# A change to a kernel

A Trainium2 kernel in Tile. Each change is traced through the code before it is run; then its result is given, and at the end why.

## The inputs

From the reference program:

~~~python
D_MODEL = 1024
BATCH = 1
SEQ = 2048
DEPTH = 2
CHUNK = 64
PLE_DIM = 256
N_A = DEPTH // 2
N_B = DEPTH - N_A
POOL_WINDOWS = (2, 4, 8, 16)
N_POOL_GROUPS = len(POOL_WINDOWS)
POOL_GROUP_DIM = D_MODEL // N_POOL_GROUPS
POOL_WMAX = max(POOL_WINDOWS)
SB_HEADS = 16
SB_HEAD_DIM = D_MODEL // SB_HEADS
SB_SCALE = SB_HEAD_DIM ** -0.5
Q_BLOCK = 128
EPS = 1e-6
kernel_name = "yoco_pool_stickbreaking_hybrid"
_drawn_inputs = setup_inputs
def setup_inputs(seed: int = 0) -> dict:
    key = jax.random.key(seed)
    ks = jax.random.split(key, 20)
    D, C = D_MODEL, POOL_GROUP_DIM
    f32 = jnp.float32
    def nrm(k, shape, fan_in, gain=1.0):
        return jax.random.normal(k, shape, f32) * (gain * fan_in ** -0.5)
    def gain(k, shape):
        return 1.0 + 0.05 * jax.random.normal(k, shape, f32)
    return {
        "x": jax.random.normal(ks[0], (BATCH, SEQ, D), f32),
        "p": jax.random.normal(ks[1], (DEPTH, BATCH, SEQ, PLE_DIM), f32),
        "a_norm": gain(ks[2], (N_A, D)),
        "a_w_in": nrm(ks[3], (N_A, D, 2 * D), D),
        "a_w_group": nrm(ks[4], (N_A, N_POOL_GROUPS, C, C), C),
        "a_scale": gain(ks[5], (N_A, D)),
        "a_w_out": nrm(ks[6], (N_A, D, D), D, 0.5),
        "kv_norm": gain(ks[7], (D,)),
        "w_kv": nrm(ks[8], (D, 2 * D), D),
        "k_norm": gain(ks[9], (SB_HEAD_DIM,)),
        "b_norm": gain(ks[10], (N_B, D)),
        "b_w_in": nrm(ks[11], (N_B, D, 2 * D), D),
        "b_q_norm": gain(ks[12], (N_B, SB_HEAD_DIM)),
        "b_w_out": nrm(ks[13], (N_B, D, D), D, 0.5),
        "ple_w": nrm(ks[14], (DEPTH, PLE_DIM, D), PLE_DIM, 0.5),
        "ple_gate_w": nrm(ks[15], (DEPTH, D, D), D),
    }
def setup_inputs(seed=0):
    import zlib
    import numpy as np
    out = dict(_drawn_inputs(seed))
    spreads = {}
    factors = {'a_norm': 3.169,
     'a_scale': 4.426,
     'kv_norm': 6.002,
     'k_norm': 8.0,
     'b_norm': 5.954,
     'b_q_norm': 8.0}
    for name, (base, spread) in spreads.items():
        noise = np.random.default_rng([zlib.crc32(name.encode()), seed]).standard_normal(out[name].shape)
        drawn = base * np.exp(spread * noise) if base else spread * noise
        out[name] = __import__('jax').numpy.asarray(drawn.astype(out[name].dtype))
    for name, factor in factors.items():
        out[name] = (out[name] * factor).astype(out[name].dtype)
    return out
~~~

## The kernel

This version passes the check below. Parts that the changes do not touch are left out, as marked.

~~~python
from contextlib import ExitStack
import concourse.bass as bass
import concourse.tile as tile
from concourse import mybir
from concourse._compat import with_exitstack
from concourse.masks import make_identity
F32 = mybir.dt.float32
F32R = mybir.dt.float32r
AF = mybir.ActivationFunctionType
ALU = mybir.AluOpType
AX = mybir.AxisListType
P = 128
D = 1024
S = 2048
KT = D // P
NH = 16
HD = 64
PLE = 256
W5 = 512
NSUB = S // W5
EPS = 1e-6
WIN = (2, 4, 8, 16)
STEPS = 22
HALO = 16
def f(ap):
    return ap.bitcast(F32)
@with_exitstack
def trunk_kernel(ctx, tc, x, xt, pt0, wut, cols, heads, zin, grp, aout, agate, aple,
                 bq, kv, bz, bout, bgate, bple, outt):
    nc = tc.nc
    V, A, G, T = nc.vector, nc.scalar, nc.gpsimd, nc.tensor
    cp = ctx.enter_context(tc.tile_pool(name="cp", bufs=1))
    dram = ctx.enter_context(tc.tile_pool(name="dram", bufs=1, space=bass.MemoryType.DRAM))
    ident = cp.tile([P, P], F32, name="ident")
    make_identity(nc, ident)
    ones = cp.tile([P, 1], F32, name="ones")
    V.memset(ones, 1.0)
    neghalf = cp.tile([P, 8], F32, name="neghalf")
    V.memset(neghalf, -0.5)
    rcnt = cp.tile([P, 4, HALO], F32, name="rcnt")
# ... lines 41 to 44 left out
    g_a = cp.tile([P, KT], F32, name="g_a")
    gains = cp.tile([P, 3 * KT], F32, name="gains")
    g_s, g_b, g_kv = (gains[:, i * KT : (i + 1) * KT] for i in range(3))
    gqk = cp.tile([P, 1], F32, name="gqk")
    r2all = cp.tile([P, NSUB, 4], F32, name="r2all")
    r2s = [r2all[:, s, :] for s in range(NSUB)]
    x2d = [[dram.tile([P, W5], F32, name=f"x2d{s}_{o}") for o in range(KT)] for s in range(NSUB)]
    x2p = [[dram.tile([P, 2, W5], F32, name=f"x2p{s}_{o}") for o in range(KT)] for s in range(NSUB - 1)]
    zd = [[dram.tile([P, W5], F32, name=f"zd{s}_{o}") for o in range(KT)] for s in range(NSUB)]
    qd = [[dram.tile([P, 2, W5], F32, name=f"qd{s}_{m}") for m in range(NH // 2)] for s in range(NSUB)]
    kd = [[dram.tile([P, 2, W5], F32, name=f"kd{s}_{m}") for m in range(NH // 2)] for s in range(NSUB)]
    vd = [[dram.tile([8, P, 4, P], F32, name=f"vd{s}_{b}") for b in range(2)] for s in range(NSUB)]
    ve = [[dram.tile([4, W5], F32, name=f"ve{s}_{b}") for b in range(2)] for s in range(NSUB)]
    wod = [dram.tile([P, 2, 2, 4, P], F32, name=f"wod{o}") for o in range(KT)]
    wgd = [dram.tile([P, 2, 2, 4, P], F32, name=f"wgd{o}") for o in range(KT)]
    wzd = [dram.tile([P, 2, 2, 4, P], F32, name=f"wzd{o}") for o in range(KT)]
    wld = [dram.tile([P, 2, 2, P], F32, name=f"wld{o}") for o in range(KT)]
    def rsqrt_mean(out_ap, ss, n, pool, tag):
        w = ss.shape[-1]
        ms = pool.tile([P, w], F32, tag=tag + "ms", name="ms")
        G.tensor_scalar(out=ms, in0=ss, scalar1=1.0 / n, scalar2=EPS, op0=ALU.mult, op1=ALU.add)
        G.tensor_tensor(out=out_ap, in0=ms, in1=neghalf[:, 0:w], op=ALU.pow)
    state = {"w": 0, "first": True, "raw": 0, "u": 0, "d": 0, "pin": True, "mid": None}
    split_once = {}
    pend = []
    def queue(**io_):
        ins = nc.sync.dma_start(**io_)
        if state["pin"]:
            tc.keep_in_program_order(ins)
        return ins
    def stored_late():
        now, pend[:] = list(pend), []
        for fn in now:
            fn()
    class Weights:
        def __init__(self, src, kts, c0, n, gain=None, kept=None, stay=lambda ins: ins, first=None):
            self.src, self.c0, self.n, self.gain, self.kept, self.stay = src, c0, n, gain, kept, stay
            self.kk = min(W5 // n, kts)
            self.units, self.raws, self.first = [], {}, first
            self.k0s = list(range(0, kts, self.kk))
        def part(self, half):
            return self.k0s if len(self.k0s) <= 4 and not half else self.k0s[4 * half : 4 * half + 4]
        def reread(self):
            if (self.kept, self.c0, 0) in split_once and not self.units:
                for k0 in self.part(0):
                    state["u"] += 1
                    self.units.append(wp[state["u"] % 2].tile([P, 2, self.kk, self.n], F32R, tag="wpair", name="wpair"))
                    queue(out=f(self.units[-1]), in_=split_once[self.kept, self.c0, k0])
        def fetch(self, half=0):
            for k0 in self.part(half):
                if (self.kept, self.c0, k0) in split_once:
                    continue
                state["raw"] += 1
                if state["raw"] % 3:
                    raw = io.tile([P, self.kk, self.n], F32, tag="io", name="wraw")
                else:
                    raw = wraw.tile([P, self.kk, self.n], F32, tag="wraw", name="wraw")
                queue(out=raw, in_=self.src[self.c0 // self.n, k0 // self.kk])
                self.raws[k0] = raw
        def convert(self, half=0):
            kk, n, gain, kept, c0 = self.kk, self.n, self.gain, self.kept, self.c0
            if self.first and not half:
                self.first()
            self.reread()
            for k0 in self.part(half):
                if (kept, c0, k0) in split_once:
                    continue
                state["u"] += 1
                pr = wp[state["u"] % 2].tile([P, 2, kk, n], F32R, tag="wpair", name="wpair")
                self.units.append(pr)
                raw = self.raws.pop(k0)
                if gain is None:
                    self.stay(A.copy(out=pr[:, 0], in_=raw))
                    state["w"] += 1
                    (G if state["w"] % 3 else V).tensor_tensor(out=pr[:, 1], in0=raw, in1=f(pr[:, 0]), op=ALU.subtract)
                else:
                    for j in range(kk):
                        g = gain[:, k0 + j : k0 + j + 1]
                        A.activation(out=pr[:, 0, j], in_=raw[:, j], func=AF.Identity, scale=g)
                        V.scalar_tensor_tensor(out=pr[:, 1, j], in0=raw[:, j], scalar=g, in1=f(pr[:, 0, j]),
                                               op0=ALU.mult, op1=ALU.subtract)
                if kept is not None:
                    d = split_once[kept, c0, k0] = dram.tile([P, 2, kk, n], F32, name=f"{kept}_{c0}_{k0}")
                    pend.append(lambda d=d, pr=pr: queue(out=d, in_=f(pr)))
    def wst(units, kt, hl, c0, n=P):
        kk = units[0].shape[2]
        return units[kt // kk][:, hl, kt % kk, c0 : c0 + n]
    def product(pss_, units, acts, c0s, order=None, beside=(), begin=True, end=True):
        beside = iter(beside)
        order = order or range(len(acts))
        for kt in order:
            for ps, c0 in zip(pss_, c0s):
                T.matmul(ps, wst(units, kt, 0, c0), acts[kt][:, 0], start=(begin and kt == order[0]), stop=False)
                T.matmul(ps, wst(units, kt, 0, c0), acts[kt][:, 1], start=False, stop=False)
                T.matmul(ps, wst(units, kt, 1, c0), acts[kt][:, 0], start=False,
                         stop=(end and kt == order[-1]))
            next(beside, None)
            if kt == order[2 % len(order)]:
                stored_late()
            if kt == order[-1] and state["mid"]:
                state.pop("mid")()
                state["mid"] = None
        for _ in beside:
            pass
    io = ctx.enter_context(tc.tile_pool(name="io", bufs=10))
    act = ctx.enter_context(tc.tile_pool(name="act", bufs=18))
    wboth = ctx.enter_context(tc.tile_pool(name="wboth", bufs=6))
    psboth = ctx.enter_context(tc.tile_pool(name="psboth", bufs=2, space=bass.MemoryType.PSUM))
    def pair(nm):
        return act.tile([P, 2, W5], F32R, tag="act", name=nm)
    def load_q(c, h):
        qa = io.tile([P, W5], F32R, tag="io", name="qa")
        qb = io.tile([P, W5], F32R, tag="io", name="qb")
        rows = qd[c][h // 2][h % 2 * HD : (h % 2 + 1) * HD]
        for l in range(2):
            nc.sync.dma_start(out=f(qa)[l * HD : (l + 1) * HD], in_=rows[:, l])
            nc.sync.dma_start(out=f(qb)[(1 - l) * HD : (2 - l) * HD], in_=rows[:, l])
        return qa, qb
    def load_k(kc, h):
        kk = io.tile([P, W5], F32R, tag="io", name="kk")
        rows = kd[kc][h // 2][h % 2 * HD : (h % 2 + 1) * HD]
        for l in range(2):
            nc.sync.dma_start(out=f(kk)[l * HD : (l + 1) * HD], in_=rows[:, l])
        return kk
    def load_v(kc, h):
        vv = io.tile([P, 4, P], F32R, tag="io", name="vv")
        nc.sync.dma_start(out=f(vv), in_=vd[kc][h // 8][h % 8])
        return vv
    def stored(src):
        units = []
        for u in [src[:, 0], src[:, 1]] if len(src.shape) == 5 else [src]:
            pr = wboth.tile([P, 2, u.shape[2], P], F32R, tag="wpair", name="wpair")
            nc.sync.dma_start(out=f(pr), in_=u)
            units.append(pr)
        return units
    early = {"v": [], "s": []}
    with ExitStack() as st:
        wraw = st.enter_context(tc.tile_pool(name="wraw", bufs=3))
        wpair = st.enter_context(tc.tile_pool(name="wpair", bufs=6))
        wp = (wpair, wboth)
        t2 = st.enter_context(tc.tile_pool(name="t2", bufs=2))
        psd = st.enter_context(tc.tile_pool(name="psd", bufs=4, space=bass.MemoryType.PSUM))
        pst = st.enter_context(tc.tile_pool(name="pst", bufs=2, space=bass.MemoryType.PSUM))
        def dense():
            state["d"] += 1
            return (psd if state["d"] % 3 else psboth).tile([P, W5], F32, tag="psd", name="psd")
        def turned():
            return pst.tile([P, 4, P], F32, tag="pst", name="pst")
        def tmp(nm):
            return t2.tile([P, W5], F32, tag="tmp", name=nm, bufs=8)
        hp = st.enter_context(tc.tile_pool(name="hp", bufs=1))
        halo = [[hp.tile([P, HALO], F32, name=f"halo{o}_{i}") for i in range(2)] for o in range(KT)]
        for o in range(KT):
            V.memset(halo[o][0], 0.0)
        def bcast(r, nm, rb=None):
            ps = turned()
            for j in range(4):
                ins = T.transpose(ps[:, j, :], r[:, j : j + 1].to_broadcast([P, P]), ident)
                if j == 0:
                    tc.keep_in_program_order(ins)
            if rb is None:
                rb = t2.tile([P, W5], F32, tag="rb", name="rb" + nm, bufs=1)
            A.copy(out=rb, in_=ps.rearrange("q j t -> q (j t)"))
            return rb
        def split(pr, src, lo):
            A.copy(out=pr[:, 0], in_=src)
            lo.tensor_tensor(out=pr[:, 1], in0=src, in1=f(pr[:, 0]), op=ALU.subtract)
        lag = []
        late = []
        def settle():
            while late:
                late.pop(0)()
        chunk = [{"zs": {}, "m": {}, "fold": {}} for _ in range(NSUB)]
        def load_x(s, q):
            xs = chunk[s].setdefault("xs", [])
            for o in (2 * q, 2 * q + 1):
                xin = io.tile([P, W5], F32, tag="io", name="xin")
                where = dict(out=xin, in_=xt[o * P : (o + 1) * P, s * W5 : (s + 1) * W5])
                if s or o:
                    queue(**where)
                else:
                    tc.keep_in_program_order(nc.scalar.dma_start(**where))
                xs.append(xin)
        def load_tokens(s, q):
            xn = f(pair("xn")).rearrange("q e n -> q (e n)")
            t0 = s * W5 + q * P
            queue(out=xn, in_=x[0, t0 : t0 + P, :])
            chunk[s].setdefault("xn", []).append(xn)
        def prep(s):
            stay = (lambda ins: ins) if s else tc.keep_in_program_order
            xs, col = chunk[s]["xs"], chunk[s].setdefault("x", [])
            parts = t2.tile([P, 4], F32, tag="parts", name="parts")
            def squares(q):
                xn = chunk[s]["xn"][q]
                stay(A.activation(out=xn, in_=xn, func=AF.Square, accum_out=parts[:, q : q + 1]))
            def norm():
                r = t2.tile([P, 4], F32, tag="rx", name="rx")
                rsqrt_mean(r, parts, D, t2, "x")
                chunk[s]["r"] = r
            def summed():
                acc = chunk[0].pop("acc0")
                ps = turned()
                for j in range(4):
                    T.matmul(ps[:, 0, j : j + 1], acc[:, j * P : (j + 1) * P], ones, start=True, stop=True)
                A.copy(out=parts, in_=ps[:, 0, 0:4])
                norm()
            if not s:
                chunk[0]["summed"] = summed
            for o in range(KT):
                if not s and o % 2 == 0:
                    first_weights(o // 2)
                pr = pair("xp")
                stay(A.copy(out=pr[:, 0], in_=xs[o]))
                stay(V.tensor_tensor(out=pr[:, 1], in0=xs[o], in1=f(pr[:, 0]), op=ALU.subtract))
                col.append(pr)
                if s and o % 2:
                    squares(o // 2)
                if s and o == KT - 1:
                    norm()
                yield
            if s:
                return
            for o in range(KT):
                sq = tmp("sqx")
                stay(A.activation(out=sq, in_=xs[o], func=AF.Square))
                if o:
                    V.tensor_tensor(out=acc, in0=acc, in1=sq, op=ALU.add)
                else:
                    acc = sq
                if o % 4 == 3:
                    yield
            chunk[0]["acc0"] = acc
        wz0 = {"raw": [], "pair": []}
        def load_first(g):
            wz0["c0"] = D + g * 256
            for q in range(4):
                raw = (wraw if q < 3 else io).tile([P, 2, 256], F32, tag="wraw" if q < 3 else "io", name="wraw")
                queue(out=raw, in_=zin[4 + g, q])
                wz0["raw"].append(raw)
                load_x(0, q)
                if not q:
                    tc.keep_in_program_order(nc.scalar.dma_start(out=g_a, in_=cols[:, 0:KT]))
                    load_gains()
        def first_weights(q):
            raw = wz0["raw"][q]
            state["u"] += 1
            pr = wp[state["u"] % 2].tile([P, 2, 2, 256], F32R, tag="wpair", name="wpair")
            for j in range(2):
                ga = g_a[:, 2 * q + j : 2 * q + j + 1]
                tc.keep_in_program_order(
                    A.activation(out=pr[:, 0, j], in_=raw[:, j], func=AF.Identity, scale=ga))
                V.scalar_tensor_tensor(out=pr[:, 1, j], in0=raw[:, j], scalar=ga, in1=f(pr[:, 0, j]),
                                       op0=ALU.mult, op1=ALU.subtract)
            wz0["pair"].append(pr)
            def store():
                d = split_once["wi", wz0["c0"], 2 * q] = dram.tile([P, 2, 2, 256], F32, name=f"wz0_{q}")
                queue(out=d, in_=f(pr))
            late.append(store)
        def first_beside():
            raws, wg = chunk[0]["fold"].pop(3)
            lead, folded = prep(0), fold(3, raws, wg)
            next(lead)
            next(lead)
            def behind():
                for kt in range(KT):
                    next(lead, None)
                    if kt == 7:
                        for _ in lead:
                            pass
                    if kt == 4:
                        maps[3].convert()
                        wg.extend(maps[3].units)
                    if kt > 2:
                        next(folded, None)
                    yield
                yield from folded
            return behind()
        def load_fold(g):
            raws = []
            wg = []
            if g < 3:
                maps[g] = Weights(grp[g], 2, 0, 256)
                maps[g].fetch()
                maps[g].convert()
                wg += maps[g].units
            for ct in range(2):
                raw = f(pair("uraw")).rearrange("q e n -> q (e n)")
                c0 = g * 256 + ct * P
                queue(out=raw, in_=wut[c0 : c0 + P, :])
                raws.append(raw)
            return raws, wg
        def fold(g, raws, wg):
            units = chunk[0].setdefault("wu", {})[g] = []
            wts = []
            stay = tc.keep_in_program_order if g == 3 else lambda ins: ins
            def across(i):
                wt = pair("wt")
                src = raws[i % 2][:, i // 2 * W5 : (i // 2 + 1) * W5]
                stay(A.copy(out=wt[:, 0], in_=src))
                stay(V.tensor_tensor(out=wt[:, 1], in0=src, in1=f(wt[:, 0]), op=ALU.subtract))
                wts.append(wt)
            def mapped(i):
                ps = dense()
                for e in range(2):
                    n = 0
                    for ct in range(2):
                        ks = slice((i % 2 * 2 + e) * P, (i % 2 * 2 + e + 1) * P)
                        for wh, gh in ((0, 0), (0, 1), (1, 0)):
                            T.matmul(ps[:, e * 256 : (e + 1) * 256], wts[i // 2 * 2 + ct][:, wh, ks], wg[0][:, gh, ct, :],
                                     start=(n == 0), stop=(n == 5))
                            n += 1
                state["u"] += 1
                pr = wp[state["u"] % 2].tile([P, 2, 2, 256], F32R, tag="wpair", name="wpair")
                for e in range(2):
                    ga = g_a[:, 2 * i + e : 2 * i + e + 1]
                    stay(A.activation(out=pr[:, 0, e], in_=ps[:, e * 256 : (e + 1) * 256], func=AF.Identity, scale=ga))
                    stay(V.scalar_tensor_tensor(out=pr[:, 1, e], in0=ps[:, e * 256 : (e + 1) * 256], scalar=ga,
                                                in1=f(pr[:, 0, e]), op0=ALU.mult, op1=ALU.subtract))
                units.append(pr)
                d = split_once["wi", g * 256, 2 * i] = dram.tile([P, 2, 2, 256], F32, name=f"wu_{g}_{i}")
                pend.append(lambda: queue(out=d, in_=f(pr)))
            for i in range(4):
                across(i)
                yield
            for i in range(4):
                mapped(i)
                yield
        def run_z(s, g, wz):
            ck = chunk[s]
            if s:
                beside = ()
            elif g == 3:
                beside = first_beside()
                wz = wz0["pair"]
            else:
                beside = fold(g, *ck["fold"].pop(g))
            pss2 = [dense(), dense()]
            product(pss2, wz, ck["x"], (0, P), range(KT), beside)
            settle()
            if not s and g == 3:
                ck["z3"] = pss2
                return
            if "rb" not in ck:
                ck["rb"] = bcast(ck["r"], "x")
            gate_of(ck, g, pss2)
        def gate_of(ck, g, pss2):
            zs = []
            for k in range(2):
                zr, sg = tmp("zr"), tmp("sg")
                V.tensor_tensor(out=zr, in0=pss2[k], in1=ck["rb"], op=ALU.mult)
                A.activation(out=sg, in_=zr, func=AF.Sigmoid)
                G.tensor_tensor(out=zr, in0=zr, in1=sg, op=ALU.mult)
                zs.append(zr)
            ck["zs"][g] = zs
        def run_u(s, g, wu):
            ck, win = chunk[s], WIN[g]
            pss2 = [dense(), dense()]
            product(pss2, wu or ck["wu"].pop(g), ck["x"], (0, P))
            if "z3" in ck:
                ck.pop("summed")()
                ck["rb"] = bcast(ck["r"], "x")
                gate_of(ck, g, ck.pop("z3"))
            for k in range(2):
                o = 2 * g + k
                ub = t2.tile([P, HALO + W5], F32, tag="ub", name="ub", bufs=2)
                G.tensor_copy(out=ub[:, 0:HALO], in_=halo[o][s % 2])
                V.tensor_tensor(out=ub[:, HALO:], in0=pss2[k], in1=ck["rb"], op=ALU.mult)
                G.tensor_copy(out=halo[o][(s + 1) % 2], in_=ub[:, W5 : W5 + HALO])
                cur, lo, sh = ub, 0, 1
                while sh < win:
                    nx = t2.tile([P, HALO + W5], F32, tag="us", name="us", bufs=2)
                    lo += sh
                    (G if sh in (2, 4) else V).tensor_tensor(
                        out=nx[:, lo:], in0=cur[:, lo:], in1=cur[:, lo - sh : HALO + W5 - sh], op=ALU.add)
                    cur, sh = nx, sh * 2
                po = tmp("po")
                V.scalar_tensor_tensor(out=po, in0=cur[:, HALO:], scalar=1.0 / win, in1=ub[:, HALO:],
                                       op0=ALU.mult, op1=ALU.subtract)
                if s == 0:
                    t0 = t2.tile([P, HALO], F32, tag="t0", name="t0", bufs=1)
                    V.tensor_tensor(out=t0, in0=cur[:, HALO : 2 * HALO], in1=rcnt[:, g], op=ALU.mult)
                    V.tensor_tensor(out=po[:, 0:HALO], in0=t0, in1=ub[:, HALO : 2 * HALO], op=ALU.subtract)
                V.scalar_tensor_tensor(out=po, in0=po, scalar=g_s[:, o : o + 1], in1=ck["zs"][g][k],
                                       op0=ALU.mult, op1=ALU.mult)
                pr = ck["m"][o] = pair("mp")
                if g:
                    late.append(lambda pr=pr, po=po: split(pr, po, G))
                else:
                    split(pr, po, V)
        def whole(prs, nm):
            ts = []
            for pr in prs:
                ts.append(tmp(nm))
                G.tensor_tensor(out=ts[-1], in0=f(pr[:, 0]), in1=f(pr[:, 1]), op=ALU.add)
            return ts
        def run_o(s, b, wo):
# ... lines 441 to 453 left out
            residual(s, ts, pss2)
        def residual(s, ts, pss2):
            ck = chunk[s]
            for t, ps in zip(ts, pss2):
                V.tensor_tensor(out=t, in0=ps, in1=t, op=ALU.add)
            for t in ts:
                pr = pair("x1")
                split(pr, t, V)
                ck.setdefault("x1", []).append(pr)
        def load_p(s):
            col = []
            for k in range(2):
                pin = io.tile([P, W5], F32, tag="io", name="pin")
                queue(out=pin, in_=pt0[0, k * P : (k + 1) * P, s * W5 : (s + 1) * W5])
                pr = pair("ple")
                split(pr, pin, V)
                col.append(pr)
            chunk[s]["p"] = col
        def run_g(s, b, wg, wl):
# ... lines 473 to 493 left out
            for k in range(2):
# ... lines 495 to 497 left out
                if o:
                    na = t2.tile([P, W5], F32, tag="acc", name="acc")
# ... lines 500 to 502 left out
        def run_kvq(s, kind, b, ws):
            ck = chunk[s]
            for j0 in (0, 2):
# ... lines 506 to 521 left out
                if "r2" not in ck:
# ... lines 523 to 526 left out
                    ss = t2.tile([P, 4], F32, tag="ssx", name="ss2")
# ... lines 528 to 546 left out
        def token_major(s, kind, b, j, ps):
# ... lines 548 to 550 left out
            if kind == "v":
# ... lines 552 to 554 left out
                else:
                    vr = t2.tile([P, 8, HD], F32, tag="tmp", name="vr", bufs=8)
                    vs = t2.tile([P, 8, HD], F32, tag="qn", name="vs", bufs=5)
# ... lines 558 to 561 left out
                start(out=ve[s][b][j : j + 1], in_=vr.rearrange("q h d -> q (h d)")[P - 1 : P])
                def shifted(stay=lambda ins: ins):
                    for lo, hi in ((0, 112), (112, P - 1)):
                        stay(start(out=vs[lo + 1 : hi + 1], in_=vr[lo:hi]))
                    if j:
                        stay(start(out=vs[0:1], in_=prev[P - 1 : P]))
                    elif s:
                        stay(start(out=vs[0:1].rearrange("q h d -> q (h d)"), in_=ve[s - 1][b][3:4]))
                    else:
                        V.memset(vs[0:1], 0.0)
# ... lines 572 to 577 left out
        def differences(s, b, j, vr, vs):
            if s == NSUB - 1 and b:
                stay = tc.keep_in_program_order
                vv = pair("vv").rearrange("q e (g n) -> q (e g) n", n=2 * HD).rearrange("q h (e d) -> q h e d", d=HD)
            else:
                stay = lambda ins: ins
                vv = t2.tile([P, 8, 2, HD], F32R, tag="t4", name="vv", bufs=4)
            stay(G.tensor_tensor(out=vs, in0=vs, in1=vr, op=ALU.subtract))
            stay(A.copy(out=vv[:, :, 0, :], in_=vs))
            stay(V.tensor_tensor(out=vv[:, :, 1, :], in0=vs, in1=f(vv[:, :, 0, :]), op=ALU.subtract))
            stay(queue(
                out=vd[s][b][:, :, j, :].rearrange("h q n -> q h n"), in_=f(vv).rearrange("q h e d -> q h (e d)")))
        def keyed(s, kind, b, j, ps8, rj):
            qs = t2.tile([P, 8, HD], F32, tag="tmp", name="qs", bufs=8)
            A.activation(out=qs, in_=ps8, func=AF.Identity, scale=rj)
            sq = t2.tile([P, 8, HD], F32, tag="tmp", name="sqq", bufs=8)
            A.activation(out=sq, in_=qs, func=AF.Square)
            ss = t2.tile([P, 8], F32, tag="ssq", name="ssq")
            V.tensor_reduce(out=ss, in_=sq, op=ALU.add, axis=AX.X)
            rq = t2.tile([P, 8], F32, tag="rq", name="rq")
            rsqrt_mean(rq, ss, HD, t2, "q")
            return lambda: normed(s, kind, b, j, qs, rq)
        def normed(s, kind, b, j, qs, rq):
            qn = t2.tile([P, 8, HD], F32, tag="qn", name="qn", bufs=5)
            tc.keep_in_program_order(
                V.tensor_tensor(out=qn, in0=qs, in1=rq.unsqueeze(2).to_broadcast([P, 8, HD]), op=ALU.mult))
            rows = chunk[s].setdefault((kind, b), [])
            rows.append(qn)
            if j < 3:
                return
            def finish(m):
                pt = turned()
                for i in range(4):
                    ins = T.transpose(pt[:, i, :], rows[i][:, 2 * m : 2 * m + 2, :].rearrange("q h d -> q (h d)"), ident)
                    if i == 0:
                        tc.keep_in_program_order(ins)
                pt = pt.rearrange("q j t -> q (j t)")
                hl = t2.tile([P, 2, W5], F32R, tag="t4", name="hl", bufs=4)
                if kind == "k":
                    split(hl, pt, V)
                else:
                    A.activation(out=hl[:, 0], in_=pt, func=AF.Identity, scale=gqk)
                    V.scalar_tensor_tensor(out=hl[:, 1], in0=pt, scalar=gqk, in1=f(hl[:, 0]),
                                           op0=ALU.mult, op1=ALU.subtract)
                queue(out=(kd if kind == "k" else qd)[s][4 * b + m], in_=f(hl))
            for m in range(4):
                lag.append(lambda m=m: finish(m))
        def load_gains():
            nc.scalar.dma_start(out=gains, in_=cols[:, KT:])
            gs = t2.tile([P, 2], F32, tag="gs", name="gs", bufs=1)
            nc.scalar.dma_start(out=gs, in_=heads)
            V.scalar_tensor_tensor(out=gqk, in0=gs[:, 1:2], scalar=HD ** -0.5, in1=gs[:, 0:1],
                                   op0=ALU.mult, op1=ALU.mult)
        steps = []
        for s in range(NSUB):
            for g in (3, 2, 1, 0):
                def load(g=g, s=s, z=0):
                    if not s and not z:
                        return (None,)
                    def first():
                        chunk[0]["fold"][g] = load_fold(g)
                    return (Weights(zin, KT, z * D + g * 256, 256, g_a, "wi", first=first if not s and g < 3 else None),)
                steps.append((lambda load=load: load(z=1), lambda *w, s=s, g=g: run_z(s, g, *w)))
                steps.append((load, lambda *w, s=s, g=g: run_u(s, g, *w)))
            for b in range(4):
                steps.append((lambda b=b: (Weights(aout, KT, b * 256, 256),),
                              lambda *w, s=s, b=b: run_o(s, b, *w)))
            for b in range(4):
                steps.append((lambda b=b: (Weights(agate, KT, b * 256, 256),
                                           Weights(aple, 2, b * 256, 256)),
                              lambda *w, s=s, b=b: run_g(s, b, *w)))
            for kind, wsrc, base, gain in (("q", bq, 0, g_b), ("k", kv, 0, g_kv), ("v", kv, D, g_kv)):
                for b in range(2):
                    def load(wsrc=wsrc, base=base, b=b, gain=gain, s=s, kind=kind):
                        return (Weights(wsrc, KT, base + b * W5, W5, gain),)
                    steps.append((load, lambda *w, s=s, kind=kind, b=b: run_kvq(s, kind, b, *w)))
        def keep(src, kts, k0, o, dst, gain=None):
            raw = io.tile([P, kts, P], F32, tag="io", name="kraw")
            queue(out=raw, in_=src[o, k0 // kts])
            def parted():
                pr = t2.tile([P, 2, kts, P], F32R, tag="t4", name="kpair", bufs=4)
                if gain is None:
                    split(pr, raw, G)
                else:
                    for j in range(kts):
                        g = gain[:, k0 + j : k0 + j + 1]
                        A.activation(out=pr[:, 0, j], in_=raw[:, j], func=AF.Identity, scale=g)
                        V.scalar_tensor_tensor(out=pr[:, 1, j], in0=raw[:, j], scalar=g, in1=f(pr[:, 0, j]),
                                               op0=ALU.mult, op1=ALU.subtract)
                pend.append(lambda: queue(out=dst, in_=f(pr)))
            waiting.append(parted)
        waiting = []
        kept = []
        for o in range(KT):
            for i in range(2):
                kept.append(lambda o=o, i=i: keep(bz, 4, 4 * i, o, wzd[o][:, i], g_b))
                kept.append(lambda o=o, i=i: keep(bout, 4, 4 * i, o, wod[o][:, i]))
                kept.append(lambda o=o, i=i: keep(bgate, 4, 4 * i, o, wgd[o][:, i]))
            kept.append(lambda o=o: keep(bple, 2, 0, o, wld[o]))
        maps = {3: Weights(grp[3], 2, 0, 256, stay=tc.keep_in_program_order)}
        load_first(3)
        chunk[0]["fold"][3] = load_fold(3)
        maps[3].fetch()
        state["first"] = False
        warm = t2.tile([P, 1], F32, tag="warm", name="warm", bufs=1)
        tc.keep_in_program_order(A.activation(out=warm, in_=ones, func=AF.Identity, scale=ones))
        ps = dense()
        for _ in range(10):
            T.matmul(ps[:, 0:P], ident, ident, start=True, stop=True)
        fed = [load() for load, _ in steps]
        def feed(i, act_, half=0):
            for w in fed[i] if i < len(steps) else ():
                if w and w.part(half):
                    getattr(w, act_)(half)
        for i, (_, run) in enumerate(steps):
            wide = i + 1 < len(steps) and any(w and len(w.k0s) > 4 for w in fed[i + 1])
            if i:
                feed(i + 1, "convert")
            if i // STEPS and i % STEPS < 6:
                for w in fed[i + 2]:
                    w.reread()
            if wide:
                feed(i + 1, "fetch", 1)
                def mid(i=i):
                    feed(i + 1, "convert", 1)
                    feed(i + 2, "fetch")
                state["mid"] = mid
            elif not i:
                feed(2, "fetch")
            else:
# ... lines 708 to 713 left out
            for fn in done:
                fn()
            step, s = i % STEPS, i // STEPS
            if step >= 8 and (s + 1 < NSUB or step < 16):
                kept.pop(0)()
                if s + 1 < NSUB and step in (8, 12):
                    kept.pop(0)()
            run(*[w and w.units for w in fed[i]])
        assert not kept
        settle()
        stored_late()
        state["pin"] = False
    with ExitStack() as st:
        kap = st.enter_context(tc.tile_pool(name="kap", bufs=1))
        ppool = st.enter_context(tc.tile_pool(name="ppool", bufs=12))
        t2 = st.enter_context(tc.tile_pool(name="s2", bufs=2))
        psa = st.enter_context(tc.tile_pool(name="psa", bufs=2, space=bass.MemoryType.PSUM))
        pso = st.enter_context(tc.tile_pool(name="pso", bufs=2, space=bass.MemoryType.PSUM))
        psl = st.enter_context(tc.tile_pool(name="psl", bufs=2, space=bass.MemoryType.PSUM))
        NK = 4
        kaps = [kap.tile([P, W5], F32, name=f"kap{i}") for i in range(NK)]
        zeros = kap.tile([P, 1], F32, name="zeros")
        V.memset(zeros, 0.0)
        ahead = kap.tile([P, W5], F32, name="ahead")
# ... lines 738 to 742 left out
        def soon(k, fn):
            if tail[0]:
                fn()
                return lambda: None
            item = (now[0] + k, len(due), fn)
            due.append(item)
            def force():
                if item in due:
                    due.remove(item)
                    fn()
            return force
        def settle(n=None):
            while due and (n is None or min(due, key=lambda d: d[0])[0] <= n):
                item = min(due, key=lambda d: d[0])
                due.remove(item)
                item[2]()
        def stay(ins):
            return ins if tail[0] else tc.keep_in_program_order(ins)
        def load_ends(c):
            raw = t2.tile([8, W5], F32, tag="tmp", name="ends", bufs=4)
            for b in range(2):
                nc.sync.dma_start(out=raw[4 * b : 4 * b + 4], in_=ve[c][b])
            def turned():
                pt = psa.tile([P, 4, 8], F32, tag="psa", name="psae")
                for m in range(4):
                    T.transpose(pt[:, m, :], raw[:, m * P : (m + 1) * P], ident[0:8, 0:8])
                en = t2.tile([P, NH // 2, 4], F32, tag="en", name="en")
                A.copy(out=en.rearrange("q (b m) j -> q m b j", b=2), in_=pt.rearrange("q m (b j) -> q m b j", b=2))
                ends[c] = en
            return turned
        def front(st, j):
            w = (j + 1) * P if st["diag"] else W5
            r0 = W5 - w
            ps = psl.tile([P, W5], F32, tag="psl", name="psl")
# ... lines 777 to 783 left out
            def scan():
                pp = ppool.tile([P, W5], F32, tag="pp", name="pp")
                if st["diag"]:
                    V.tensor_tensor_scan(out=pp[:, r0:][:, ::-1], data0=kp[:, r0:][:, ::-1],
                                         data1=ahead[:, r0:][:, ::-1], initial=1.0, op0=ALU.mult, op1=ALU.max)
                else:
                    V.tensor_tensor_scan(out=pp[:, ::-1], data0=kp[:, ::-1], data1=zeros.to_broadcast([P, W5]),
                                         initial=st["carry"][j], op0=ALU.mult, op1=ALU.add)
                st["carry"][j] = pp[:, r0 : r0 + 1]
                st["a"].append((pp, r0))
            return scan
        def turn(st, kt):
            j0 = kt if st["diag"] else 0
            pt = psa.tile([P, W5], F32, tag="psa", name="psa")
            for j in range(j0, 4):
                pp, r0 = st["a"][j]
                T.transpose(pt[:, j * P : (j + 1) * P], pp[:, r0 + kt * P : r0 + (kt + 1) * P], ident)
            at = t2.tile([P, 2, W5], F32R, tag="at", name="at", bufs=3)
            cs = slice(j0 * P, W5)
            A.copy(out=at[:, 0, cs], in_=pt[:, cs])
            V.tensor_tensor(out=at[:, 1, cs], in0=pt[:, cs], in1=f(at[:, 0, cs]), op=ALU.subtract)
            st["at"][kt] = at
        def gather(st, kt):
            cs = slice((kt if st["diag"] else 0) * P, W5)
            if st["diag"] and kt == 0:
                st["o"].append(pso.tile([P, W5], F32, tag="pso", name="pso"))
# ... lines 810 to 812 left out
            if st["last"] and kt == 3:
                half, os, c, h2 = st["h"] % 2, st["os"], st["c"], st["h"] // 2
                mine, other = slice(half * HD, (half + 1) * HD), slice((1 - half) * HD, (2 - half) * HD)
                def gated():
                    zt = t2.tile([P, W5], F32, tag="zt", name="zt", bufs=1)
                    nc.sync.dma_start(out=zt, in_=zd[c][h2])
                    for j in range(4):
                        js = slice(j * P, (j + 1) * P)
                        stay(A.activation(out=os[:, js], in_=os[:, js], func=AF.Identity,
                                          bias=ends[c][:, h2, j : j + 1]))
                    G.tensor_tensor(out=os, in0=os, in1=zt, op=ALU.mult)
# ... lines 824 to 828 left out
        def dense():
            if tail[0] and tail[0] % 4:
                tail[0] += 1
                return psl.tile([P, W5], F32, tag="psl", name="psdt")
            if tail[0]:
                tail[0] += 1
            return psboth.tile([P, W5], F32, tag="psd", name="psd")
        def piecewise(ps, units, acts, c0):
            n = len(acts)
            for kt in range(n):
                T.matmul(ps, wst(units, kt, 0, c0), acts[kt][:, 0], start=(kt == 0), stop=False)
                yield
                T.matmul(ps, wst(units, kt, 0, c0), acts[kt][:, 1], start=False, stop=False)
                yield
                T.matmul(ps, wst(units, kt, 1, c0), acts[kt][:, 0], start=False, stop=(kt == n - 1))
                yield
        def pair_up(c):
            if len(ogs[c]) < len(outs[c]):
                os = outs[c][len(ogs[c])]
                pr = pair("og")
                stay(A.copy(out=pr[:, 0], in_=os))
                soon(1, lambda: V.tensor_tensor(out=pr[:, 1], in0=os, in1=f(pr[:, 0]), op=ALU.subtract))
                ogs[c].append(pr)
        def gate_z(c):
# ... lines 853 to 857 left out
            ps = (psl if "w" in early else psa).tile([P, 4, P], F32, tag="psl" if "w" in early else "psa", name="psar")
            for j in range(4):
                T.transpose(ps[:, j, :], r2s[c][:, j : j + 1].to_broadcast([P, P]), ident)
            rb = kap.tile([P, W5], F32, tag="rb", name="rb")
            A.copy(out=rb, in_=ps.rearrange("q j t -> q (j t)"))
            for o in range(KT):
# ... lines 864 to 866 left out
                zr = t2.tile([P, W5], F32, tag="tmp", name="zr", bufs=4)
                V.tensor_tensor(out=zr, in0=ps, in1=rb, op=ALU.mult)
                def silu(o=o, zr=zr):
                    sg = t2.tile([P, W5], F32, tag="tmp", name="sgz", bufs=4)
                    stay(A.activation(out=sg, in_=zr, func=AF.Sigmoid))
                    G.tensor_tensor(out=zr, in0=zr, in1=sg, op=ALU.mult)
                    nc.sync.dma_start(out=zd[c][o], in_=zr)
# ... lines 874 to 876 left out
        POSTZ = 8 * 24
        POST = 8 * 24 + 8 * 31 + 2
        def post(c):
            pin = t2.tile([P, 2, W5], F32, tag="pin", name="pin", bufs=1)
# ... lines 881 to 885 left out
            for o in range(KT):
                wo = stored(wod[o])
                xr = t2.tile([P, W5], F32, tag="tmp", name="xr", bufs=4)
# ... lines 889 to 893 left out
                def halves(pr=pr, xr=xr):
                    stay(A.copy(out=pr[:, 0], in_=xr))
                    G.tensor_tensor(out=pr[:, 1], in0=xr, in1=f(pr[:, 0]), op=ALU.subtract)
# ... lines 897 to 899 left out
            for k in range(2):
                pr = t2.tile([P, 2, W5], F32R, tag="ple", name="ple")
# ... lines 902 to 907 left out
            for o in range(KT):
# ... lines 909 to 912 left out
                sg = t2.tile([P, W5], F32, tag="tmp", name="sg", bufs=4)
# ... lines 914 to 919 left out
                summed = soon(2, lambda o=o, sg=sg: V.tensor_tensor(out=sg, in0=sg, in1=f(x3[o][:, 0]), op=ALU.add))
                def finish(o=o, sg=sg, summed=summed):
                    summed()
                    nc.sync.dma_start(out=outt[o * P : (o + 1) * P, c * W5 : (c + 1) * W5], in_=sg)
# ... lines 924 to 930 left out
            yield
        def beside(c):
            if c < NSUB - 1:
                yield from post(c + 1)
                return
            for cz in range(c, -1, -1):
                yield from gate_z(cz)
        outs = {c: [] for c in range(NSUB)}
        ogs = {c: [] for c in range(NSUB)}
        slots = []
# ... lines 941 to 945 left out
        LAG_T, LAG_G = 6, 8
        AHEAD = 4
# ... lines 948 to 950 left out
        def begin(i):
            c, h, kc = slots[i]
            if kc == c:
                if h == 1:
                    early["ends"] = load_ends(c)
                os = head["os"] if h % 2 else t2.tile([P, W5], F32, tag="os", name="os", bufs=9)
                head.clear()
                head.update(q=early.pop("q", None) or load_q(c, h), carry=[None] * 4, o=[], os=os)
            kk = early["k"].pop(0) if early["k"] else load_k(kc, h)
            active[i] = dict(head, c=c, h=h, k=kk, v=load_v(kc, h), diag=kc == c, last=kc == 0, a=[], at={})
# ... lines 961 to 1002 left out
        for _ in filler:
            settle()
        tail[0] = 1
        for _ in post(0):
            pass
def kernel(**inputs):
# ... lines 1009 to 1013 left out
    def columns(v):
        return _np.asarray(v).reshape(-1, P).T
    def packed(w, n, k):
        w = _np.asarray(w)
        kk = w.shape[0] // P // k
        return w.reshape(kk, k, P, -1, n).transpose(3, 0, 2, 1, 4)
    given = {n: _np.asarray(v) for n, v in inputs.items()}
    laid = {
# ... lines 1022 to 1027 left out
        "heads": _np.stack([_np.tile(given["k_norm"], 2), _np.tile(given["b_q_norm"][0], 2)], axis=1),
# ... lines 1029 to 1042 left out
    for name, v in laid.items():
        a = _np.ascontiguousarray(v)
        arrays[f"in_{name}_dram"] = a
        args.append(nc.dram_tensor(f"in_{name}_dram", a.shape, _mybir.dt.from_np(a.dtype), kind="ExternalInput").ap())
    args.append(nc.dram_tensor("out_0_dram", (D, S), F32, kind="ExternalOutput").ap())
# ... lines 1048 to 1052 left out
~~~

## The check

Each version is built for the chip and then run in the instruction-level simulator with its race detector on. The run must end, and the outputs must be finite and agree with the reference within bounds. A version can fail by a data race, a semaphore race, a deadlock, NaN or inf, wrong values, a read of memory that it has not written, or a refusal by the build. The simulator fills memory that was never written with NaN and refuses most reads of bytes that still belong to an earlier tile. Tile gives a tile its slot at its first write; tiles of one tag take their slots in the order in which the code first writes them, while other ready work may be reordered; a deadlock over slots is found when the kernel is built.

## Change 1, to the kernel above

~~~diff
--- before.py
+++ after.py
@@ -77,10 +77,10 @@
         for fn in now:
             fn()
     class Weights:
-        def __init__(self, src, kts, c0, n, gain=None, kept=None, stay=lambda ins: ins, first=None):
+        def __init__(self, src, kts, c0, n, gain=None, kept=None, stay=lambda ins: ins):
             self.src, self.c0, self.n, self.gain, self.kept, self.stay = src, c0, n, gain, kept, stay
             self.kk = min(W5 // n, kts)
-            self.units, self.raws, self.first = [], {}, first
+            self.units, self.raws = [], {}
             self.k0s = list(range(0, kts, self.kk))
         def part(self, half):
             return self.k0s if len(self.k0s) <= 4 and not half else self.k0s[4 * half : 4 * half + 4]
@@ -103,8 +103,6 @@
                 self.raws[k0] = raw
         def convert(self, half=0):
             kk, n, gain, kept, c0 = self.kk, self.n, self.gain, self.kept, self.c0
-            if self.first and not half:
-                self.first()
             self.reread()
             for k0 in self.part(half):
                 if (kept, c0, k0) in split_once:
@@ -251,11 +249,11 @@
             if not s:
                 chunk[0]["summed"] = summed
             for o in range(KT):
-                if not s and o % 2 == 0:
-                    first_weights(o // 2)
+                low = (lambda: None) if s else first_weights(o)
                 pr = pair("xp")
                 stay(A.copy(out=pr[:, 0], in_=xs[o]))
                 stay(V.tensor_tensor(out=pr[:, 1], in0=xs[o], in1=f(pr[:, 0]), op=ALU.subtract))
+                low()
                 col.append(pr)
                 if s and o % 2:
                     squares(o // 2)
@@ -277,29 +275,33 @@
         wz0 = {"raw": [], "pair": []}
         def load_first(g):
             wz0["c0"] = D + g * 256
+            tc.keep_in_program_order(nc.scalar.dma_start(out=g_a, in_=cols[:, 0:KT]))
             for q in range(4):
                 raw = (wraw if q < 3 else io).tile([P, 2, 256], F32, tag="wraw" if q < 3 else "io", name="wraw")
                 queue(out=raw, in_=zin[4 + g, q])
                 wz0["raw"].append(raw)
                 load_x(0, q)
                 if not q:
-                    tc.keep_in_program_order(nc.scalar.dma_start(out=g_a, in_=cols[:, 0:KT]))
                     load_gains()
-        def first_weights(q):
-            raw = wz0["raw"][q]
-            state["u"] += 1
-            pr = wp[state["u"] % 2].tile([P, 2, 2, 256], F32R, tag="wpair", name="wpair")
-            for j in range(2):
-                ga = g_a[:, 2 * q + j : 2 * q + j + 1]
+        def first_weights(o):
+            q, j = o // 2, o % 2
+            raw, ga = wz0["raw"][q], g_a[:, o : o + 1]
+            if not j:
+                state["u"] += 1
+                wz0["pair"].append(wp[state["u"] % 2].tile([P, 2, 2, 256], F32R, tag="wpair", name="wpair"))
+            pr = wz0["pair"][q]
+            tc.keep_in_program_order(
+                A.activation(out=pr[:, 0, j], in_=raw[:, j], func=AF.Identity, scale=ga))
+            def low():
                 tc.keep_in_program_order(
-                    A.activation(out=pr[:, 0, j], in_=raw[:, j], func=AF.Identity, scale=ga))
-                V.scalar_tensor_tensor(out=pr[:, 1, j], in0=raw[:, j], scalar=ga, in1=f(pr[:, 0, j]),
-                                       op0=ALU.mult, op1=ALU.subtract)
-            wz0["pair"].append(pr)
+                    V.scalar_tensor_tensor(out=pr[:, 1, j], in0=raw[:, j], scalar=ga, in1=f(pr[:, 0, j]),
+                                           op0=ALU.mult, op1=ALU.subtract))
             def store():
                 d = split_once["wi", wz0["c0"], 2 * q] = dram.tile([P, 2, 2, 256], F32, name=f"wz0_{q}")
                 queue(out=d, in_=f(pr))
-            late.append(store)
+            if j:
+                late.append(store)
+            return low
         def first_beside():
             raws, wg = chunk[0]["fold"].pop(3)
             lead, folded = prep(0), fold(3, raws, wg)
@@ -325,8 +327,6 @@
             if g < 3:
                 maps[g] = Weights(grp[g], 2, 0, 256)
                 maps[g].fetch()
-                maps[g].convert()
-                wg += maps[g].units
             for ct in range(2):
                 raw = f(pair("uraw")).rearrange("q e n -> q (e n)")
                 c0 = g * 256 + ct * P
@@ -365,19 +365,26 @@
                 pend.append(lambda: queue(out=d, in_=f(pr)))
             for i in range(4):
                 across(i)
+                if i == 2 and g < 3:
+                    maps[g].convert()
+                    wg.extend(maps[g].units)
                 yield
             for i in range(4):
                 mapped(i)
                 yield
+        def second_beside(g):
+            folded = fold(g, *chunk[0]["fold"].pop(g))
+            for kt in range(KT):
+                next(folded, None)
+                if kt == 4 and "summed" in chunk[0]:
+                    chunk[0].pop("summed")()
+                yield
         def run_z(s, g, wz):
             ck = chunk[s]
-            if s:
-                beside = ()
-            elif g == 3:
+            beside = ()
+            if not s and g == 3:
                 beside = first_beside()
                 wz = wz0["pair"]
-            else:
-                beside = fold(g, *ck["fold"].pop(g))
             pss2 = [dense(), dense()]
             product(pss2, wz, ck["x"], (0, P), range(KT), beside)
             settle()
@@ -399,9 +406,8 @@
         def run_u(s, g, wu):
             ck, win = chunk[s], WIN[g]
             pss2 = [dense(), dense()]
-            product(pss2, wu or ck["wu"].pop(g), ck["x"], (0, P))
+            product(pss2, wu or ck["wu"].pop(g), ck["x"], (0, P), None, second_beside(g - 1) if g and not s else ())
             if "z3" in ck:
-                ck.pop("summed")()
                 ck["rb"] = bcast(ck["r"], "x")
                 gate_of(ck, g, ck.pop("z3"))
             for k in range(2):
@@ -634,9 +640,7 @@
                 def load(g=g, s=s, z=0):
                     if not s and not z:
                         return (None,)
-                    def first():
-                        chunk[0]["fold"][g] = load_fold(g)
-                    return (Weights(zin, KT, z * D + g * 256, 256, g_a, "wi", first=first if not s and g < 3 else None),)
+                    return (Weights(zin, KT, z * D + g * 256, 256, g_a, "wi"),)
                 steps.append((lambda load=load: load(z=1), lambda *w, s=s, g=g: run_z(s, g, *w)))
                 steps.append((load, lambda *w, s=s, g=g: run_u(s, g, *w)))
             for b in range(4):
@@ -682,7 +686,7 @@
         warm = t2.tile([P, 1], F32, tag="warm", name="warm", bufs=1)
         tc.keep_in_program_order(A.activation(out=warm, in_=ones, func=AF.Identity, scale=ones))
         ps = dense()
-        for _ in range(10):
+        for _ in range(12):
             T.matmul(ps[:, 0:P], ident, ident, start=True, stop=True)
         fed = [load() for load, _ in steps]
         def feed(i, act_, half=0):
@@ -714,9 +718,11 @@
             for fn in done:
                 fn()
             step, s = i % STEPS, i // STEPS
-            if step >= 8 and (s + 1 < NSUB or step < 16):
+            if not s and step in (0, 2, 4):
+                chunk[0]["fold"][2 - step // 2] = load_fold(2 - step // 2)
+            if step >= (8 if s else 10) and (s + 1 < NSUB or step < 16):
                 kept.pop(0)()
-                if s + 1 < NSUB and step in (8, 12):
+                if s + 1 < NSUB and step in ((8, 12) if s else (10, 12, 14, 16)):
                     kept.pop(0)()
             run(*[w and w.units for w in fed[i]])
         assert not kept
~~~

### Trace

1. Diff, in order.
 - `Weights` loses `first` and `convert` loses its call.
 - `prep` calls `first_weights(o)` per `o` and runs `low()` after the `xp` split; tags `wpair`, `act`.
 - `load_first` moves the `g_a` DMA ahead of the loop.
 - `first_weights` fills one half of a `[P,2,2,256]` pair per call, pins the Vector half, and queues the store when `j` is 1.
 - `load_fold` no longer converts `maps[g]`; `fold` converts at `i == 2`.
 - New `second_beside(g)` runs a fold and `summed` beside `run_u`; `run_z` for g<3 has no fold.
 - `run_u` drops its call of `summed`.
 - `load` drops `first`; warm matmuls go from 10 to 12.
 - The step loop calls `load_fold` at steps 0, 2, 4 and shifts the `kept` pops.

2. `kept` count. The list holds 8*(2*3+1)=56 entries. s=0: steps 10..21 give 12, plus 4 extras, 16. s=1 and s=2: 14+2=16 each. s=3: steps 8..15 give 8. The total is 56, so `assert not kept` holds.

3. First weights. Does a matmul read a half not yet written? Two `next(lead)` calls write o=0,1 first. After kt=0 comes o=2, after kt=1 o=3, and after kt=5 o=7. At kt=2 the product reads `units[1]` half 0, written at o=2. At kt=7 it reads `units[3]` half 1, written at o=7. `low()` runs before the `yield`, so both precision halves exist. `pr`, `raw`, `ga`, `j` are locals of each call. The store is appended at `j=1` and emitted by `settle()` after both halves. Closed.

4. `g_a`. It is now written before any reader, on the scalar queue; Tile orders the reads behind its completion. `load_gains` reads other columns. Closed.

5. Fold data. Step 0 sets `fold[2]`, step 1 pops it in `run_u(0,3)`; steps 2/3 handle g=1 and steps 4/5 handle g=0. At g=0 `if g and not s` gives `()`. The fold has eight yields and `second_beside` makes eight `next` calls: across 0..3 at kt 0..3, mapped 0..3 at kt 4..7. `maps[g].convert()` at i=2 extends the same list `wg` before `mapped(0)` reads `wg[0]`. `wu[2]` is complete before step 3 pops it. `acc0` is set in step 0, before `summed` at kt=4 of step 1. Closed.

6. Act slots (18). Step 0: uraw3 2 + uraw2 2 + xp 8 + wt 4 = 16. Step 5: xp 8, mp 4, uraw 2, wt 4 = 18, with the late mp pair written only at step 6's `settle`. It fits.

7. Raw slots. First loads use wraw 3, io 9, and `maps[3]` is raw 1 (io), making 10. `feed(2,"fetch")` takes raws 2 to 5, and `maps[2]` is raw 6 in wraw. These pinned loads wait for step 0's conversions and squares, none of which needs a later load. Closed on what is printed; the fetch branch is partly left out.

8. Pair slots (6+6). z3 is u=1..4, maps[3] 5, wu3 6..9, z2 10..13, maps[2] 14, wu2 15..18. wpair: 2,4,6,8,10,12 fill it, then 14 takes 2's, 16 takes 4's, 18 takes 6's. u6 is read at kt=0,1 and its store is emitted at kt=2 by `stored_late()`, before u18 at kt=7. wboth: 13, 15, 17 replace 1, 3, 5. Closed.

9. PSUM. `dense()` sends each third call to `psboth` (2 slots), the rest to `psd` (4). Warm is d=1. In step 0 `pss2` is d=2,3 and fold(3) is d=4..7, so psboth holds d3 and d6. `ck["z3"] = pss2` keeps d2 and d3 past step 0. In step 1 `pss2` is d=8,9; d9 takes d6's slot. `second_beside(2)` then makes d10, d11 (psd), d12 (psboth) and d13 (psd).
 Who frees a psboth slot for d12? d3 is read by `gate_of(ck, g, ck.pop("z3"))`, and d9 by the `ub` multiply. Both come after `product`, and both read `ck["rb"]`.

10. Follow that wait. `mapped(2)` is emitted at kt=6, and its first matmul waits for d3 or d9. Both readers need `rb`, made by `A.copy` from the `bcast` transposes. The j=0 transpose carries `tc.keep_in_program_order(ins)` and is emitted after the whole product, thus after `mapped(2)`, on the same TensorE. If the pin holds it behind earlier TensorE instructions, the chain closes: matmul of d12 -> slot of d3/d9 -> V read -> `rb` -> transpose j=0 -> matmul of d12. Moving `summed` to kt=4 frees only `r`, not `rb`.

11. Could reordering escape? Product kt=7 is unpinned and may pass the blocked matmul, but that alone frees neither slot. If the pin orders only pinned instructions among themselves, the transpose may pass too and the build succeeds. The code pins a single transpose out of four here and in `finish`, and a lone Vector multiply in `normed`; such lone pins fit an order against all earlier work of the engine better. The Trainium skill does not say what the pin covers. In the old code no fold ran inside `run_u(0,3)`, so no third psboth tile was wanted while d3 and d9 were held.

12. Later folds. Step 2 uses d14,15, consumed at once. Step 3: d16,17 for the product, fold d18..21, with psboth taken by 18 and 21 only. Step 5: d24,25, fold d26..29, psboth 24 and 27. Each has a free slot. Only step 1 is tight.

13. Weighing. Data, counts and the other slots close. The one fault is the psboth wait: two slots held by z3 and by `run_u`'s second accumulator while `mapped(2)` wants a third ahead of the pinned transpose that alone leads to a release. It would be met when the kernel is built. The forecast is a slot deadlock, with the pin's reach as the remaining doubt.

Verdict before the run: it deadlocks (chance of passing: 42 in 100).

### Result

The version deadlocked.

~~~text
DeadlockException: Deadlock detected!
Tile ub_1128 (needed by I-1129, InstTensorCopy from kernel.py::416) is waiting for a slot of tag 'ub' (without tag= or offset=, a tile's tag is its name) of pool 't2' (bufs=2); all of that tag's slots are held by ub_839, ub_858.
Tile wraw_408 (needed by I-409, InstDMACopy from kernel.py::71) is waiting for a slot of tag 'io' of pool 'io' (bufs=10); all of that tag's slots are held by wraw_381, wraw_391, xin_361, xin_363, xin_371, xin_373, xin_377, xin_379, xin_383, xin_385.
If the tiles on a line above must be live at the same time, raise bufs= for their tag or give some of them another tag.
  line 1054, in kernel: with _tile.TileContext(nc) as tc:
~~~

## Trying a fix

The message names io and `ub`, not the `psd` wait of step 10. Its ten io holders are eight `xin`, `wraw_381` (fourth `load_first` raw) and `wraw_391` (`maps[3]`). `wraw_408` is the first load of `feed(2, "fetch")`. The added call `load_fold(2)` runs behind that fetch but before `run` of step 0. Its `uraw` pairs precede every `xp` pair in tag `act`, so no `xp` may be written before them; their pinned loads stand behind `wraw_408`, which needs an `xin` that only `prep` frees. `ub_1128` merely waits behind the resulting standstill. A repair must put the `uraw` writes after step 0's pairs: call `load_fold` after `run`. Separately, steps 9 and 10 show a possible psboth cycle at `mapped(2)`; reading `z3` at kt 5 removes it.

~~~diff
--- before.py
+++ after.py
@@ -379,4 +379,7 @@
                 if kt == 4 and "summed" in chunk[0]:
                     chunk[0].pop("summed")()
+                if kt == 5 and "z3" in chunk[0]:
+                    chunk[0]["rb"] = bcast(chunk[0]["r"], "x")
+                    gate_of(chunk[0], 3, chunk[0].pop("z3"))
                 yield
         def run_z(s, g, wz):
@@ -408,7 +411,4 @@
             pss2 = [dense(), dense()]
             product(pss2, wu or ck["wu"].pop(g), ck["x"], (0, P), None, second_beside(g - 1) if g and not s else ())
-            if "z3" in ck:
-                ck["rb"] = bcast(ck["r"], "x")
-                gate_of(ck, g, ck.pop("z3"))
             for k in range(2):
                 o = 2 * g + k
@@ -719,6 +719,4 @@
                 fn()
             step, s = i % STEPS, i // STEPS
-            if not s and step in (0, 2, 4):
-                chunk[0]["fold"][2 - step // 2] = load_fold(2 - step // 2)
             if step >= (8 if s else 10) and (s + 1 < NSUB or step < 16):
                 kept.pop(0)()
@@ -726,4 +724,6 @@
                     kept.pop(0)()
             run(*[w and w.units for w in fed[i]])
+            if not s and step in (0, 2, 4):
+                chunk[0]["fold"][2 - step // 2] = load_fold(2 - step // 2)
         assert not kept
         settle()
~~~

With `load_fold` after `run`, the `xp` and `wt` pairs of step 0 precede `uraw` in `act`; `prep` frees the `xin` slots and `wraw_408` proceeds. The raw numbers and their pools stay as they were. `gate_of` at kt 5 frees the psboth slot of `z3` before `mapped(2)` asks for one. The `act` peak stays at 18 in step 5, which leaves nothing spare; a pair likely held by a left-out line is the main doubt. Chance of passing: 74 in 100.

The patched version passed the check.

The run confirms that the build no longer stops and the outputs agree, without a run on a chip. The last two hunks, which move `load_fold` behind `run`, cure the fault; the move gives up queuing `uraw` loads ahead of `run`, at steps 2 and 4 too, where no message asked for it. The first two hunks, which read `z3` at `kt == 5`, are unproven. "needs an `xin` that only `prep` frees" is too narrow: either `wraw` holder would also do, but the pinned ScalarE instructions that read those two stand behind the first `xp` copy as well. "A repair must put the `uraw` writes after step 0's pairs" is too strong: the `uraw` loads queued ahead of the load that waits would also break this cycle; this was not tried. The doubt about a left-out pair was a guess.

## Why change 1 failed

The rule that decides the case is the check's statement that tiles of one tag are first written in code order, joined to the pins that `queue` puts on the loads. Free `act` slots do not help against it. Before the change `load_fold(2)` was reached through `first` in `convert`, which the loop feeds at step 1, so every pair and square of step 0 had already been emitted.

On a chip. The build stops while the instructions are being ordered, so no program exists and nothing reaches a chip.

The trace in hindsight. The forecast was right, but by a wrong cause. Step 7 is false in "none of which needs a later load": the first `xp` copy needs the later `uraw` loads through `act` order. Step 6 counted 16 of 18 slots correctly but did not test that order. Steps 10 and 11 built a `psboth` chain on a guess about the reach of a pin ("fit an order against all earlier work of the engine better"). The message names no `psd` tile, and the build had already stood still over step 0. The patched version reads `z3` before `mapped(2)`, so its pass does not test that chain either. Step 13 is false in "the other slots close" and "The one fault is the psboth wait": the blocked slots were `io`, in step 0. Step 12 holds as a count of `psboth` slots.

To carry over. When a load into a shared tag is moved ahead of compute that first-writes the same tag, check the pinned queue in front of that load: if an earlier load there waits for slots which that compute frees, the order closes a cycle even with slots to spare in the shared tag. The rule comes from the check's statement on first-write order, together with the code's pins.
